# A change to a kernel

A Trainium2 kernel in raw Bass. Each change is traced through the code before it is run; then its result is given, and at the end why.

## The inputs

From the reference program:

~~~python
D_MODEL = 1024
BATCH = 1
SEQ = 512
DEPTH = 2
GRID_W = 64
Q_BLOCK = 128
N_BRANCHES = 4
BRANCH_WIDTH = 256
A_Q_HEADS = 4
A_KV_HEADS = 2
A_HEAD_DIM = 64
ROPE_THETA = 10000.0
SSM_HEADS = 4
SSM_HEAD_DIM = 64
SSM_GROUPS = 2
SSM_STATE = 128
SSM_CONV = 5
SSM_CHUNK = 128
DIFF_HEADS = 4
DIFF_QK_DIM = 32
DIFF_V_DIM = 64
REL_BUCKETS = 32
REL_MAX_DIST = 128
SGU_GROUPS = 4
SGU_GROUP_DIM = 64
SGU_CHUNK = 128
N_EXPERTS = 16
EC_CAPACITY = 2
D_FF_EXPERT = 1024
PLE_DIM = 256
EPS = 1e-6
IN_SIZES = (
    A_Q_HEADS * A_HEAD_DIM, A_KV_HEADS * A_HEAD_DIM, A_KV_HEADS * A_HEAD_DIM,
    SSM_HEADS * SSM_HEAD_DIM, SSM_HEADS * SSM_HEAD_DIM,
    SSM_GROUPS * SSM_STATE, SSM_GROUPS * SSM_STATE, SSM_HEADS, SSM_HEADS,
    DIFF_HEADS * 2 * DIFF_QK_DIM, DIFF_HEADS * 2 * DIFF_QK_DIM, DIFF_HEADS * DIFF_V_DIM,
    2 * SGU_GROUPS * SGU_GROUP_DIM,
)
IN_WIDTH = sum(IN_SIZES)
CONV_CH = SSM_HEADS * SSM_HEAD_DIM + 2 * SSM_GROUPS * SSM_STATE
N_MIXERS = 2
def setup_inputs(seed=0):
    out = dict(first_inputs(seed))
    for name, value in second_inputs(seed + 1).items():
        if name != "x":
            out[name + "_2"] = value
    return out
def setup_inputs(seed=0):
    import zlib
    import numpy as np
    out = dict(_drawn_inputs(seed))
    spreads = {}
    factors = {'g_qnorm': 6.839, 'g_knorm': 6.635, 'd_skip': 2.954, 'g_ple': 3.607, 'ffn_conv_b_2': 2.77}
    for name, (base, spread) in spreads.items():
        noise = np.random.default_rng([zlib.crc32(name.encode()), seed]).standard_normal(out[name].shape)
        drawn = base * np.exp(spread * noise) if base else spread * noise
        out[name] = __import__('jax').numpy.asarray(drawn.astype(out[name].dtype))
    for name, factor in factors.items():
        out[name] = (out[name] * factor).astype(out[name].dtype)
    return out
~~~

## The kernel

This version passes the check below. Parts that the changes do not touch are left out, as marked.

~~~python
import math
from contextlib import ExitStack, contextmanager
import concourse.bass as bass
import numpy as np
from concourse import mybir
F32 = mybir.dt.float32
F32R = mybir.dt.float32r
ALU = mybir.AluOpType
ACT = mybir.ActivationFunctionType
AXX = mybir.AxisListType.X
P = 128
S = 512
D = 1024
TB = S // P
KT = D // P
# ... lines 16 to 37 left out
    def __init__(self, nc, ctx, name):
        self.sem = ctx.enter_context(nc.semaphore(name))
        self.base = 0
        self.made = 0
    def inc(self):
        self.made += 1
        return self.sem, 1
# ... lines 45 to 47 left out
    def ge(self, n):
        return self.sem, self.base + n
# ... lines 50 to 52 left out
    def __init__(self, eng, done):
        self.eng, self.done = eng, done
# ... lines 55 to 58 left out
    def __init__(self, nc, ctx):
        self.nc, self.ctx, self.all, self.free = nc, ctx, {}, []
# ... lines 61 to 81 left out
    def __init__(self, srcs, groups, needs=None, pre_act=None, pre_dve=None):
        self.srcs, self.groups, self.needs, self.pre_act, self.pre_dve = srcs, groups, needs, pre_act, pre_dve
        self.elems = elements(srcs)
class Group:
    def __init__(self, steps, n, act=None, dve=None):
        self.steps, self.n, self.act, self.dve, self.needs, self.step_needs = steps, n, act, dve, None, {}
class Ring:
    def __init__(self, v, ctx, size, raw_slots, at=None):
        nc, sig = v.nc, v.sig
        def sb(name, i, dt):
            if at is None:
                return ctx.enter_context(nc.sbuf_tensor(v.name(f"{name}{i}"), [P, size], dt))
            n = {"w_raw": 0, "w_hi": raw_slots, "w_lo": raw_slots + 2}[name] + i
            return nc.alloc_sbuf_tensor_at(v.name(f"{name}{i}"), [P, size], dt, offset=at + n * size * 4)
        self.RAW = raw_slots
        self.raw = [sb("w_raw", i, F32) for i in range(raw_slots)]
        self.w_hi, self.w_lo = [sb("w_hi", i, F32R) for i in range(2)], [sb("w_lo", i, F32R) for i in range(2)]
        self.loaded = [sig(f"w_loaded{i}") for i in range(raw_slots)]
        self.hi_made, self.lo_made = sig("w_hi_made"), sig("w_lo_made")
        self.hi_start, self.lo_start = self.hi_made.made, self.lo_made.made
        self.tiles, self.due, self.elems, self.summed = 0, {}, {}, {}
        self.highs = self.rests = 0
# ... lines 104 to 113 left out
        for at, src in srcs:
# ... lines 115 to 134 left out
class Dense:
    def __init__(self, v, ctx, tiles, raw_slots=3, banks=None, at=None, ring=None, first_banks=()):
        self.v, self.tiles = v, tiles
        sig = v.sig
# ... lines 139 to 141 left out
        self.first, self.flat = [], []
# ... lines 143 to 146 left out
        summed = sig("group_summed")
# ... lines 148 to 150 left out
        self.bank, self.before, last_in = [], [], {}
# ... lines 152 to 176 left out
    def run(self, pool=None, after_load=None, side=None, lead=None, tail=None, following=()):
        v, tiles, first, flat, ring, n0 = self.v, self.tiles, self.first, self.flat, self.ring, self.n0
        act_n, dve_n, count = self.act_n, self.dve_n, len(self.tiles)
        nc, sig = v.nc, v.sig
        summed, act_took, dve_took = sig("group_summed"), sig("act_took"), sig("dve_took")
# ... lines 182 to 278 left out
        def raw_tile_by_rows(pe):
            n = lead.tile
            groups = [(self.bank[first[n] + i][:, 0:g.n], list(operands(n, g))) for i, g in enumerate(tiles[n].groups)]
# ... lines 282 to 309 left out
        def first_tile_by_rows(pe, n):
            groups = [(self.bank[first[n] + i][:, 0:g.n], list(operands(n, g))) for i, g in enumerate(tiles[n].groups)]
# ... lines 312 to 322 left out
            for kt in range(KT):
                pe.wait_ge(*lead.lo_done.ge(kt + 1))
                for out, steps in groups:
                    st, mv, of_w = steps[kt]
                    ins = pe.matmul(out, st[not of_w], mv[of_w], start=False, stop=(kt == KT - 1))
# ... lines 328 to 376 left out
        for k, bank in enumerate(self.bank):
            v.bank_taken[id(bank)] = [act_took.ge(act_n[k]), dve_took.ge(dve_n[k])]
        sig.stage_end()
class Norm:
    tile, raw, behind, low_weights_second = 0, False, 0, False
    def __init__(self, v, turn, gains, sq, dense=None, groups=None):
        def sig(name):
            return v.sig(f"{name}{turn}")
        self.v, self.gains, self.sq, self.bank = v, gains, sq, v.ps[7]
        self.squares, self.gathered, self.summed, self.rms, self.rstd, self.rows, self.scaled, self.hi_done, self.lo_done = (
            sig(n) for n in Norm.SIGNALS)
        self.squares_before, self.gathered_before = self.squares.made, self.gathered.made
        self.kt_of = {}
        if dense:
            took = v.sig("dve_took")
            self.kt_of = {k: kt for kt, k in enumerate(groups)}
            self.adds = [(took.sem, took.base + dense.dve_n[k]) for k in groups]
    SIGNALS = ("x_squares", "squares_gathered", "squares_summed", "rms_ready", "rstd_ready", "rstd_rows", "h_scaled", "norm_hi", "norm_lo")
    def added(self, kt):
        return self.adds[kt]
    def squared(self, n):
        return self.squares.sem, self.squares_before + n
    def gathered_to(self, n):
        return self.gathered.sem, self.gathered_before + n
    def square(self, act, kt):
        act.wait_ge(*self.added(kt))
        act.activation(self.sq[:, kt, :], self.v.x[:, kt, :], ACT.Square).then_inc(*self.squares.inc())
    def gather_squares(self, eng):
        for kt in range(1, 6):
# ... lines 406 to 411 left out
        for n, kt in enumerate((0, 6, 7)):
# ... lines 413 to 426 left out
        for tb in range(TB):
# ... lines 428 to 435 left out
        for kt in range(KT):
# ... lines 437 to 440 left out
        for kt in range(KT):
# ... lines 442 to 444 left out
        kt = self.kt_of.get(k)
# ... lines 446 to 469 left out
        for kt in range(KT):
# ... lines 471 to 475 left out
class RawNorm(Norm):
    raw = True
    def __init__(self, v, turn, gains, sq, dense, groups, at, rows_at, low_at=None):
        super().__init__(v, turn, gains, sq, dense, groups)
        self.raw_hi, self.raw_lo = (v.nc.alloc_sbuf_tensor_at(v.name(n), [P, KT, S], F32R, offset=to) for n, to in (("raw_hi", at), ("raw_lo", low_at or at + 16 * 1024)))
        self.rows_kept = v.nc.alloc_sbuf_tensor_at(v.name("rstd_rows_kept"), [P, S], F32, offset=rows_at)
        self.raw_high_done, self.raw_rest_done, self.raw_summed, self.rows_copied = (v.sig(f"{n}{turn}") for n in RawNorm.RAW_SIGNALS)
        self.raw_before = self.raw_high_done.made, self.raw_rest_done.made
# ... lines 484 to 499 left out
        kt = self.kt_of.get(k)
# ... lines 501 to 504 left out
        kt = self.kt_of.get(k)
# ... lines 506 to 508 left out
        for kt in range(first, end):
# ... lines 510 to 519 left out
        for tb in range(TB):
# ... lines 521 to 523 left out
        for kt in range(self.in_tail, KT):
            self.square(act, kt)
        for kt in range(self.in_tail, KT):
# ... lines 527 to 530 left out
        for kt in range(self.rests_in_tail, KT):
# ... lines 532 to 541 left out
    def scale_row(self, dve, kt):
        v = self.v
        dve.scalar_tensor_tensor(out=v.h_plain[:, kt, :], in0=v.x[:, kt, :], scalar=self.gains[:, kt:kt + 1], in1=self.rows_kept[:],
# ... lines 545 to 547 left out
        for kt in range(KT):
# ... lines 549 to 551 left out
    def scale_sums(self, dve):
        for i, out in enumerate(self.raw_groups):
            dve.wait_ge(*self.raw_summed.ge(i + 1))
            dve.tensor_tensor(out, out, self.rows_kept[:], ALU.mult).then_inc(*self.v.sig("group_summed").inc())
# ... lines 556 to 564 stand in the diff
    def logits(self, pe, kt):
        v = self.v
        for tb in range(TB):
            last = pe.matmul(v.ps[4][:, tb * 16:(tb + 1) * 16], v.x[:, kt, tb * P:(tb + 1) * P], v.w_router[:, kt, :],
                             start=(kt == 0 and tb == 0), stop=(kt == KT - 1 and tb == TB - 1))
        return last
    def tail_pe(self, pe, k):
        kt = self.kt_of.get(k)
        if kt == 1:
            pe.wait_ge(*self.gained.ge(1))
        if kt:
# ... lines 576 to 591 stand in the diff
        return self.loaded[kt // 2]
    def gather_squares(self, dve):
        for kt in range(1, KT):
            dve.wait_ge(*self.squared(kt + 1))
            if kt >= 2:
                dve.wait_ge(*self.gathered_to(kt - 1))
            dve.tensor_tensor(self.sq[:, 0, :], self.sq[:, 0, :], self.sq[:, kt, :], ALU.add).then_inc(*self.gathered.inc())
    def sums(self, pe):
        pe.wait_ge(*self.gathered_to(KT - 1))
        for tb in range(TB):
            last = pe.matmul(self.bank[:, tb:tb + 1], self.sq[:, 0, tb * P:(tb + 1) * P], self.v.ones[:, 0:1], start=(tb == 0), stop=(tb == TB - 1))
        last.then_inc(*self.summed.inc())
# ... lines 604 to 615 left out
class DoubleNorm(Norm):
    def __init__(self, v, turn, gains, sq, dense, groups):
        super().__init__(v, turn, gains, sq, dense, groups)
        self.second_sum, self.x_gained, self.pair_order = v.sig("second_sum"), v.sig("x_gained"), v.sig("double_norm_order")
    def part(self, pe, kt):
        pe.wait_ge(*self.squared(kt + 1))
        for tb in range(TB):
# ... lines 623 to 626 left out
        kt = self.kt_of.get(k)
# ... lines 628 to 660 left out
        for kt in kts:
# ... lines 662 to 666 left out
        kt = self.kt_of.get(k)
# ... lines 668 to 691 left out
    nc, sig = v.nc, v.sig
# ... lines 693 to 696 left out
        for kt in range(KT):
# ... lines 698 to 707 left out
        for kt in range(KT):
# ... lines 709 to 714 left out
def h_slices(v, kt, c0=0, n=S):
# ... lines 716 to 720 left out
def tokens_out(v, tb, cols, n, act=None, dve=None):
# ... lines 722 to 728 left out
def out_tiles(v, w, a_hi, a_lo, kts=KT, needs=None):
    tiles = []
    for c in range(D // 256):
        groups = [Group([((kt * 256 + b * P, P), (a_hi[:, kt, :], a_lo[:, kt, :])) for kt in range(kts)], S, None, add_to_x(v, 2 * c + b)) for b in range(2)]
        tiles.append(Tile([(0, w_rows(w, c * 256, 256, kt=kts))], groups, needs=needs if c == 0 else None))
    return tiles
def k_part_tile(v, w, g, halves, needs):
    groups = [Group([((b * D + kt * P, P), halves[b]) for b in range(2)], S, None, add_to_x(v, kt)) for kt in range(KT)]
    return Tile([(0, w_rows(w, 0, D, k0=g * 256, kt=2))], groups, needs=needs)
class SmallValues:
    def __init__(self, v, layer):
        self.v, self.layer = v, slice(layer, layer + 1)
        self.cols_loaded, self.prods, self.exps = v.sig("cols_loaded"), v.sig("lambda_sums"), v.sig("lambda_exps")
# ... lines 742 to 767 left out
        at = COLS["conv_w"][0]
# ... lines 769 to 776 left out
    nc, sig = v.nc, v.sig
# ... lines 778 to 781 left out
    v.rel_wide, onehot, table = place("rel_wide", [P, W], 84 * K), place("bucket_onehot", [32, W], 64 * K), place("rel_table", [32, P], 68 * K)
# ... lines 783 to 808 left out
        for kt in range(KT):
# ... lines 810 to 824 left out
    norm.rstd_made, v.constants_here = norm.rstd.own(), loaded.own()
    sig.stage_end()
class MixerWork:
# ... lines 828 to 832 left out
    def __init__(self, v):
        nc, sig = v.nc, v.sig
        K = 1024
        def place(name, shape, at, dt=F32):
            return nc.alloc_sbuf_tensor_at(v.name(name), shape, dt, offset=v.layer_base + at)
        self.v, self.sig = v, sig
# ... lines 839 to 846 left out
        self.gate = [place(f"gate{i}", [P, S], gate_at + 2 * K * i) for i in range(3)]
# ... lines 848 to 861 left out
        self.total = [place(f"total{i}", [P, 8], e_at + 32 * K + 64 * i + 32) for i in range(4)]
# ... lines 863 to 867 left out
        self.sq = [place("squares0", [P, S], 6 * K), place("squares1", [P, S], z_at), place("squares2", [P, S], z_at + 2 * K)]
        self.pair_sq = [self.sq[0], self.kf]
        self.x_tok, self.b_tok = place("x_tok", [P, TB, 256], e_at), place("b_tok", [P, TB, 256], e_at + 4 * K)
        at = e_at + 8 * K
# ... lines 872 to 924 left out
        for j, at in enumerate(self.SSM):
# ... lines 926 to 928 left out
        for j, at in enumerate(self.SSM):
# ... lines 930 to 942 left out
        for k, at in enumerate(self.CONV_GATE):
# ... lines 944 to 988 left out
        for j, at in enumerate(self.SSM):
# ... lines 990 to 1006 left out
        for u, (at, norm, _, _, _) in enumerate(self.DIFF):
            if at == slot:
                self.diff_maxima(dve, u)
        for u, (at, norm, _, _, _) in enumerate(self.DIFF):
            if norm == slot:
                self.diff_normalise(dve, u)
        for u, (at, norm, _, _, out) in enumerate(self.GQA):
# ... lines 1014 to 1038 left out
        for j, at in enumerate(self.SSM):
            if slot == at + 6:
                self.ssm_off(dve, j)
        for j, at in enumerate(self.SSM):
# ... lines 1043 to 1046 left out
        for j, at in enumerate(self.SSM):
# ... lines 1048 to 1054 left out
        sig = self.sig
# ... lines 1056 to 1075 left out
        summed, logs, rstd = (self.sig(name + s) for s in ("_summed", "_logs", "_rstd"))
# ... lines 1077 to 1309 left out
    def convolve(self, dve, k):
# ... lines 1311 to 1315 left out
        for j in range(1, 5):
            ins = dve.scalar_tensor_tensor(out=acc, in0=self.xbc[:, k, j:j + S], scalar=cw[:, 5 * k + j:5 * k + j + 1], in1=acc, op0=ALU.mult, op1=ALU.add)
# ... lines 1318 to 1406 left out
        at = 4 * d + 2 * g
# ... lines 1408 to 1454 left out
    def ssm_carry(self, dve, j):
# ... lines 1456 to 1461 left out
        for m in (1, 2):
            for i in range(2):
                at = 32 + self.chunks(d)[m] * 8 + 4 * d + 2 * g + i
                q = slice(i * 64, i * 64 + 64)
                ins = dve.scalar_tensor_tensor(out=prev[:, m, q], in0=prev[:, m - 1, q], scalar=self.decays[:, at:at + 1],
# ... lines 1467 to 1540 left out
def mixer(v, lead, turn):
    nc, sig, layer = v.nc, v.sig, v.layer
# ... lines 1543 to 1581 left out
    def merge(i, n, blk):
        def take(dve, ps):
            gate, acc = m.gate[i % 3][:], m.acc[:, blk, :]
# ... lines 1585 to 1595 left out
    for n in (3, 2, 0, 1):
        for blk in range(8):
            gate = features_out(v, 0, P, gate_tanh(i))
# ... lines 1599 to 1602 left out
    gate_groups = sum(len(t.groups) for t in tiles)
    gate_adds = sum(g.dve is not None for t in tiles for g in t.groups)
    tiles += out_tiles(v, v.io["w_out"][layer, :, :].rearrange("a k n -> (a k) n"), m.m_hi, m.m_lo, needs=None)
    loads = ExpertLoads(v)
    def side_loads(sp, n):
# ... lines 1608 to 1627 left out
        if first == 0:
            sp.wait_ge(*sig("group_summed").ge(gate_groups))
        if first >= 0:
            loads.issue(sp, first + 1)
        if first == 2:
            loads.issue(sp, 4)
    if layer.start == 0:
        v.small_values.wire(tiles, 2)
        tiles[1].pre_act = tiles[1].pre_dve = lambda eng: eng.wait_ge(*v.constants_here)
        tiles[1].needs = v.constants_here
    dense = Dense(v, None, tiles, banks=v.ps[0:2], ring=v.ring, first_banks=v.ps[5:7] if lead.raw else ())
    m.dense = dense
    tiles[-4].groups[0].needs = sig("dve_took").ge(gate_adds - 1)
# ... lines 1641 to 1647 stand in the diff
    return loads, after
def ple_first(v):
    w_ple = v.io["w_ple"][v.layer, :, :].rearrange("a k n -> (a k) n")
    return [[(0, w_rows(w_ple, 0, D, kt=2))], [(0, v.io["p_t"][v.layer, :, :].rearrange("a (k p) t -> p (a k) t", p=P))]]
class PleProducts:
    def __init__(self, v):
        self.v, self.ring = v, v.ring
        self.w, self.p = v.ring.tiles, v.ring.tiles + 1
        v.ring.tiles += 2
        self.summed, self.copied = v.sig("ple_product_summed"), v.sig("ple_product_copied")
        self.stored, self.loaded = v.sig("ple_product_stored"), v.sig("ple_product_loaded")
        self.all_summed, self.all_copied, self.all_stored = self.summed.ge(KT), self.copied.ge(KT), self.stored.ge(16 * KT)
        self.all_loaded = self.loaded.ge(16)
        for n in (self.w, self.p):
            self.ring.summed[n] = self.all_summed
        self.kept = v.nc.alloc_sbuf_tensor_at(v.name("ple_products_kept"), [P, KT, S], F32, offset=v.ring_base)
        self.out = v.nc.dram_tensor(v.name("ple_products_out"), [P, KT * S], F32, kind="Internal").ap()
        self.banks = [v.ps[i] for i in (0, 1, 2, 3, 6, 7, 0, 1)]
# ... lines 1666 to 1669 left out
    def product(self, pe, kt, bank_free=None):
# ... lines 1671 to 1688 left out
        for kt in range(KT):
# ... lines 1690 to 1701 left out
class ExpertLoads:
    NT, RING, EARLY = 12, 10, 5
    def __init__(self, v):
        self.v, self.ring = v, expert_ring(v)
        self.landed, self.first_landed = v.expert_landed, v.expert_first_landed
        self.first_tile = None
# ... lines 1708 to 1711 left out
    def issue(self, sp, g):
        v = self.v
        pair, n = divmod(g, self.NT)
        m, quarter = divmod(n, 4)
        w = v.io["w_exp_" + ("gate", "up", "down")[m]][v.layer, pair * 2:pair * 2 + 2, quarter * 256:(quarter + 1) * 256, :]
        s = self.landing(g)
        sp.dma_start(self.tile(g)[:].rearrange("p (e k) n -> p e (k n)", e=2), w.rearrange("a e (p k) n -> p (a e) (k n)", p=P)).then_inc(s.sem, 16)
# ... lines 1719 to 1721 left out
def moe(v, loads, norm, products, small):
    nc, sig = v.nc, v.sig
    NE, CAP = 16, 64
    NP = NE // 2
    NT, RING = loads.NT, loads.RING
# ... lines 1727 to 1732 left out
    with ctx:
        def sb(name, shape, dt=F32):
            return ctx.enter_context(nc.sbuf_tensor(v.name(name), shape, dt))
        if v.layer_base > nc.sbuf_base:
            sb("layer_alignment", [P, (v.layer_base - nc.sbuf_base) // 4])
        assert nc.sbuf_base == v.layer_base
        sb("expert_arena", [P, 4, 4 * D])
        xs = sb("xs", [P, TB, D])
# ... lines 1741 to 1747 stand in the diff
        first_at = nc.sbuf_base
        onehot_t = [sb(f"scatter{i}", [P, S], F32R) for i in range(2)]
# ... lines 1750 to 1753 left out
        loads.first_tile = nc.alloc_sbuf_tensor_at(v.name("expert_w_first"), [P, 4, D], F32, offset=first_at)
        assert nc.sbuf_base - first_at == 4 * D * 4
        aff_t, chosen = [xe[0:NE, 4 * i:4 * i + 4, :].rearrange("p k s -> p (k s)") for i in range(2)], onehot[0:NE, :, :].rearrange("p b s -> p (b s)")
        x_turned, xs_ready = sig("router_x_turned"), sig("xs_ready")
        logits, shifted, exped, normed, turned, t_copied, slots, slots_turned = (
            sig("router_logits"), sig("router_shifted"), sig("router_exp"), sig("affinity_ready"), sig("affinity_turned"),
# ... lines 1760 to 1769 stand in the diff
            return s.sem, base[s] + i * per[s] + n
        def scatter_bank(i, k):
            return v.ps[(6, 7, 1, 3, 1, 3, 6, 7)[k] if i < NP - 1 else 4 + k % 4]
# ... lines 1773 to 1783 stand in the diff
                loads.issue(sp, g)
            sp.wait_ge(*products.all_stored)
            loads.issue(sp, 8)
            for g in range(RING + 1, NP * NT):
                sp.wait_ge(*at(used, 0, g - RING + 1))
                loads.issue(sp, g)
            sp.wait_ge(*at(used, 0, NP * NT - 4))
            for n, srcs in enumerate(small.first):
                v.ring.load(sp, v.ring.tiles + n, srcs)
            sp.wait_ge(*at(used, 0, NP * NT - 1))
            products.load(sp, small.products)
        def vector_router(dve):
# ... lines 1796 to 1807 left out
            dve.tensor_tensor(aff[:], aff[:], few[:, 2, :].unsqueeze(2).to_broadcast([P, TB, NE]), ALU.mult).then_inc(*normed.inc())
# ... lines 1809 to 1815 left out
            order(dve.tensor_tensor_scan(other, chosen, v.ones[0:NE, 0:1].to_broadcast([NE, S]), 0.0, ALU.add, ALU.mult))
            dve.tensor_tensor(chosen, chosen, other, ALU.mult).then_inc(*slots.inc())
            dve.wait_ge(*slots_turned.ge(1))
# ... lines 1819 to 1851 stand in the diff
                ps, part = v.ps[6 + h][:].rearrange("p (k s) -> p k s", s=P), slice(4 * h, 4 * h + 4)
                dve.tensor_scalar(ye_hi[:, part, :], ps, weight[i % 2][:], None, ALU.mult).then_inc(y_high.sem, 1)
                dve.wait_ge(*at(y_high, i, h + 1))
                dve.scalar_tensor_tensor(out=ye_lo[:, part, :], in0=ps, scalar=weight[i % 2][:], in1=ye_hi[:, part, :].bitcast(F32),
                                         op0=ALU.mult, op1=ALU.subtract).then_inc(y_ready.sem, 1)
        def scalar_router(act):
            norm.square(act, KT - 1)
            products.high(act)
            norm.root(act)
            act.activation(v.unused[:], v.ones[:, 0:TB], ACT.Exp)
            act.wait_ge(*shifted.ge(1))
            act.activation(aff[:], lg[:], ACT.Exp).then_inc(*exped.inc())
            act.wait_ge(*turned.ge(1))
            act.activation(aff_t[0], v.ps[5][0:NE, :], ACT.Copy).then_inc(*t_copied.inc())
            for kt in range(KT):
                products.keep(act, kt)
            act.wait_ge(*norm.rstd.ge(1))
            for n in range(8):
                h, tb = divmod(n, TB)
                act.wait_ge(*x_turned.ge(n + 1))
                act.activation(in_blocks(xs[:, tb, h * S:(h + 1) * S]), apart(x_bank(n)), ACT.Copy, scale=v.rstd[:, tb:tb + 1]).then_inc(*xs_ready.inc())
        def scalar_pick_rows(act, i, q):
            act.wait_ge(*at(gathered, i, q + 1))
            for j in range(4):
# ... lines 1876 to 1884 stand in the diff
        def scalar_pair(act, i):
            for h in range(2):
                act.wait_ge(*(at(front, i, 1) if h == 0 else at(used, i, 4)))
                act.activation(in_blocks(act_sb[:, h, :]), apart(v.ps[2 * h]), ACT.Silu).then_inc(g_act.sem, 1)
            for h in range(2):
# ... lines 1890 to 1897 stand in the diff
            def turn(n):
                h, tb = divmod(n, TB)
# ... lines 1900 to 1903 left out
            pe.wait_ge(*norm.added(KT - 1))
            norm.logits(pe, KT - 1).then_inc(*logits.inc())
            norm.sums(pe)
            products.product(pe, 0)
            pe.wait_ge(*normed.ge(1))
            for tb in range(TB):
                last = pe.transpose(v.ps[5][0:NE, tb * P:(tb + 1) * P], aff[:, tb, :], v.ident[:])
# ... lines 1911 to 1913 left out
            for n in range(8):
                turn(n)
# ... lines 1916 to 1918 left out
            last.then_inc(*slots_turned.inc())
        def tensor_gather(pe, i, q):
# ... lines 1921 to 1927 stand in the diff
                kt = q * 4 + j
                for tb in range(TB):
# ... lines 1930 to 1943 stand in the diff
                for j in range(2):
                    for ee in range(2):
# ... lines 1946 to 1949 left out
            if m == 1 and kh == 1:
                for q in quarters:
                    pe.wait_ge(*loads.here(i * NT + 4 * m + q))
# ... lines 1953 to 1957 left out
            else:
                for q in quarters:
                    pe.wait_ge(*loads.here(i * NT + 4 * m + q))
                    mm = products(0, q)
                    if q == 3:
                        mm.then_inc(front.sem, 1)
                    products(1, q).then_inc(used.sem, 1)
        def tensor_turn_hidden(pe, i, h):
            pe.wait_ge(*at(h_ready, i, h + 1))
            for j in range(4):
                last = pe.transpose(v.ps[2 * h][:, j * P:(j + 1) * P], act_sb[:, h, j * P:(j + 1) * P], v.ident[:])
            last.then_inc(h_turned.sem, 1)
# ... lines 1970 to 1977 stand in the diff
                pe.matmul(scatter_bank(i, k)[:], ye_lo[:, k, :], onehot_t[i % 2][:], start=False, stop=True).then_inc(sc_sum.sem, 1)
        def tensor_pair(pe, i):
            gates, ups, downs = (v.ps[0], v.ps[2]), (v.ps[1], v.ps[3]), (v.ps[6], v.ps[7])
            if i == 0:
                pe.wait_ge(*products.all_copied)
            pe.wait_ge(*at(xe_taken, i, 1))
# ... lines 1984 to 1991 stand in the diff
                tensor_scatter(pe, i - 1, range(4, 8))
                pe.wait_ge(*at(sc_taken, i - 1, 6))
            tensor_weights(pe, i, 1, 0, xe, ups)
            tensor_weights(pe, i, 1, 1, xe, ups)
            for h in range(2):
                tensor_turn_hidden(pe, i, h)
                if i + 1 < NP:
                    tensor_gather(pe, i + 1, h)
            if i >= 1:
# ... lines 2001 to 2015 stand in the diff
        def _(act):
# ... lines 2017 to 2023 stand in the diff
            small.first_high(act)
        @block.tensor
        def _(pe):
# ... lines 2027 to 2029 left out
            for i in range(NP):
                tensor_pair(pe, i)
        for s, n in per.items():
            s.made += NP * n
        loads.first_landed.made += 16
        for i, s in enumerate(loads.landed):
# ... lines 2036 to 2042 stand in the diff
    def __init__(self, v, turn, products):
        K = 1024
        super().__init__(v, turn, v.gain("g_ple"), v.h_plain, None, None, v.layer_base + 4 * K, v.layer_base + 68 * K, v.layer_base + 48 * K)
        self.products, self.kept = v.nc.alloc_sbuf_tensor_at(v.name("p_products"), [P, KT, S], F32, offset=v.layer_base + 32 * K), products
        self.late_gathered = v.sig("late_squares_gathered")
        w_gate = v.io["w_ple_gate"][v.layer, :, :].rearrange("a k n -> (a k) n")
        self.first = [[(0, w_rows(w_gate, c * 256, 256))] for c in range(2)]
    def added(self, kt):
        raise NotImplementedError
# ... lines 2052 to 2057 left out
        for kt in (4, 6):
# ... lines 2059 to 2063 left out
        for n, kt in enumerate((0, 4)):
# ... lines 2065 to 2072 left out
        for kt in range(KT):
            self.raw_high(act, kt)
        for kt in range(KT):
# ... lines 2076 to 2081 left out
        for kt in range(KT):
# ... lines 2083 to 2096 left out
def ple(v, lead, turn, following, next_norm):
    nc, sig, layer = v.nc, v.sig, v.layer
    def place(name, shape, at):
        return nc.alloc_sbuf_tensor_at(v.name(name), shape, F32, offset=v.layer_base + at * 1024)
    products, sq = lead.products, place("ple_squares", [P, KT, S], 50)
    gate = [place(f"ple_gate{i}", [P, S], 20 + 2 * i) for i in range(3)]
# ... lines 2103 to 2115 left out
    dense = Dense(v, None, tiles, banks=v.ps[0:7], ring=v.ring)
    after = next_norm(sq, dense, range(KT))
    loads = late_values(v)
    if v.next_small:
        v.next_small.wire(tiles, 1)
        loads = v.next_small.load_at
    dense.run(lead=lead, tail=after, following=following, after_load=loads)
# ... lines 2123 to 2125 left out
def ffn(v, layer, lead, following, next_norm):
    nc, sig = v.nc, v.sig
# ... lines 2128 to 2131 left out
    with ExitStack() as ctx:
        def sb(name, dt=F32):
            return ctx.enter_context(nc.sbuf_tensor(v.name(name), [P, S], dt))
# ... lines 2135 to 2201 left out
        dense = Dense(v, None, tiles, banks=v.ps[0:7], ring=v.ring, first_banks=v.ps[3:5])
        after = next_norm(v.h_plain, dense, range(len(dense.flat) - KT, len(dense.flat)))
        dense.run(lead=lead, tail=after, following=following)
        return after
class ForgettingAttention:
    def __init__(self, v, ctx, dense_done):
        nc, sig = v.nc, v.sig
        def sb(name, shape, dt=F32):
            return ctx.enter_context(nc.sbuf_tensor(v.name(name), shape, dt))
        self.v, self.dense_done = v, dense_done
        two = range(2)
        self.q, self.k = [[sb(f"{n}_fox{i}", [P, 2, S]) for i in two] for n in "qk"]
        self.val = [sb(f"v_fox{i}", [P, TB, 256]) for i in two]
        self.all_rows = sb("minus_c", [P, 8, S])
        self.rows = [self.all_rows[:, 4 * i:4 * i + 4, :] for i in two]
        self.probs = [[sb(f"probs{i}{j}", [P, S]) for j in two] for i in range(3)]
        self.turned = [[sb(f"probs_t{i}{j}", [P, TB, P]) for j in two] for i in two]
        self.ident_r, self.mask_r = sb("identity_r", [P, P], F32R), sb("causal_mask_r", [P, P], F32R)
        self.o_hi, self.o_lo = sb("o_hi", [P, KT, S], F32R), sb("o_lo", [P, KT, S], F32R)
        self.nmax, self.total = [[sb(f"{n}{i}", [P, 4]) for i in range(3)] for n in ("nmax", "total")]
        self.s_ps, self.t_ps, self.o_ps = v.ps[3:5], v.ps[5:7], v.ps[7]
        (self.scored, self.maxed, self.exped, self.normed, self.probs_turned, self.copied, self.pv_done, self.hi_taken, self.lo_taken,
         self.rows_in, self.order) = (
            sig(n) for n in ("scores_ready", "max_ready", "exp_ready", "probs_ready", "probs_turned", "turned_copied", "pv_done",
                             "heads_hi_taken", "heads_lo_taken", "forget_rows_in", "side_dve_order"))
        self.units = []
        for g in range(4):
            for i in range(8):
                at, far = (9 + 8 * g + i, 1) if g < 3 else (33 + 2 * i, 2)
                self.units.append((g, i // 4, i % 4, at, far))
# ... lines 2232 to 2298 left out
    def turn(self, pe, u):
# ... lines 2300 to 2335 left out
def fox(v, lead, following, next_norm):
    nc, sig = v.nc, v.sig
# ... lines 2338 to 2341 left out
    with ExitStack() as ctx:
# ... lines 2343 to 2385 left out
        def gain(kts):
            return lambda dve: lead.gain_x(dve, kts)
# ... lines 2388 to 2407 left out
        dense = Dense(v, None, tiles, banks=v.ps[0:3], ring=v.ring, first_banks=v.ps[3:5])
        after = next_norm(v.h_plain, dense, range(len(dense.flat) - KT, len(dense.flat)))
        dense.run(after_load=forget_rows, side=a, lead=lead, tail=after, following=following)
        return after
class GatedRecurrence:
    C, NCH = 64, 8
    def __init__(self, v, ctx, dense_done):
        nc, sig = v.nc, v.sig
        def sb(name, shape, dt=F32):
            return ctx.enter_context(nc.sbuf_tensor(v.name(name), shape, dt))
        self.v, self.dense_done = v, dense_done
        two = range(2)
        self.work = sb("hgrn_work", [P, 8, S])
        self.q, self.f, self.b_sum = self.work[:, 0:2, :], self.work[:, 2:4, :], self.work[:, 4:6, :]
        self.o = self.work[:, 6:8, :]
        self.iv, self.gate = [sb(f"i_hgrn{i}", [P, TB, 256]) for i in two], [sb(f"hgrn_gate{i}", [P, 2, S]) for i in two]
        self.eb, self.enb, self.eend = [[sb(f"{n}{i}", [P, S]) for i in two] for n in ("exp_b", "exp_nb", "exp_end")]
        self.ks_t, self.masked = [sb(f"k_state_t{i}", [P, TB, P]) for i in two], [sb(f"a_masked{i}", [P, TB, P]) for i in two]
        self.state = [sb(f"state{i}", [P, self.NCH, P]) for i in two]
        self.rs = [sb(f"rs{i}", [P, S]) for i in two]
        self.o_hi, self.o_lo = sb("o_hi", [P, KT, S], F32R), sb("o_lo", [P, KT, S], F32R)
        self.decay, self.lb, self.gain = sb("chunk_decays", [P, 2, self.NCH]), sb("lower_bound", [P, 4, 8]), sb("gain_half", [P, 8])
        self.kt_ps, self.a_ps, self.u_ps, self.o_ps = v.ps[3], v.ps[4], v.ps[5:7], v.ps[7]
        (self.log_ok, self.b_ok, self.e_ok, self.ops_ok, self.a_ok, self.m_ok, self.kt_ok, self.ktc_ok, self.u_ok, self.st_ok, self.o_ok,
         self.oc_ok, self.sum_ok, self.ln_ok, self.rstd_ok, self.scaled, self.hi_taken, self.lo_taken, self.order_sig) = (
            sig(n) for n in ("logf_ready", "b_ready", "exps_ready", "operands_ready", "a_summed", "a_masked", "k_state_turned", "k_state_copied",
                             "updates_summed", "states_ready", "o_summed", "o_taken", "o_squares_summed", "o_logs", "o_rstd", "o_scaled",
                             "heads_hi_taken", "heads_lo_taken", "side_dve_order"))
# ... lines 2436 to 2537 left out
        for tb in range(TB):
# ... lines 2539 to 2541 left out
        for tb in range(TB):
# ... lines 2543 to 2588 left out
        for tb in range(TB):
# ... lines 2590 to 2626 left out
    nc, sig = v.nc, v.sig
# ... lines 2628 to 2676 left out
        dense = Dense(v, None, tiles, banks=v.ps[0:3], ring=v.ring, first_banks=v.ps[5:7])
        after = next_norm(v.h_plain, dense, range(len(dense.flat) - KT, len(dense.flat)))
        dense.run(side=r, lead=lead, tail=after, following=following)
        return after
def program(nc, io, out):
# ... lines 2682 to 2689 left out
    with ctx:
        v.sig = Signals(nc, ctx)
        def sb(n, shape, dt=F32):
            return ctx.enter_context(nc.sbuf_tensor(n, shape, dt))
        v.ps = [ctx.enter_context(nc.psum_tensor(f"bank{i}", [P, S], F32)) for i in range(8)]
        v.x = sb("x", [P, KT, S])
        v.iota64, v.eps = sb("iota64", [P, 64]), sb("eps", [P, 1])
# ... lines 2697 to 2722 left out
        with nc.Block() as v.block:
            with first:
                def sb1(n, shape):
                    return first.enter_context(nc.sbuf_tensor(n, shape, F32))
# ... lines 2727 to 2866 left out
~~~

## The check

Each version is built for the chip and then run in the instruction-level simulator with its race detector on. The run must end, and the outputs must be finite and agree with the reference within bounds. A version can fail by a data race, a semaphore race, a deadlock, NaN or inf, wrong values, a read of memory that it has not written, or a refusal by the build. The simulator fills memory that was never written with NaN and refuses most reads of bytes that still belong to an earlier tile. The race detector takes semaphore waits and drains, with what follows from them, as order. Queue order serves between TensorE's matmuls and transposes, except in the row-tile case below; on another engine it does not order a compute instruction's write after an earlier compute instruction's read, whatever the distance. It also counts as data races, when nothing orders them, two engines on one PSUM bank and 32-partition quadrant, reads included; two matmuls from different row tiles of one tiling mode into one bank and quadrant; and two Pool instructions in which different Q7 cores both read or both write the same 16 partitions, the cores being counted from each operand's start partition. A wait on an engine's compute instruction covers its earlier compute instructions. Most reads of SBUF or PSUM bytes last written under another tensor's name are refused, padding included.

## Change 1, to the kernel above

~~~diff
--- before.py
+++ after.py
@@ -556,9 +556,16 @@
 class RawFeatureNorm(RawNorm):
     behind, in_tail, rests_in_tail, gathered_in_tail, sums_row, spread_row = 1, 7, 6, 7, 5, 7
 class RouterNorm(Norm):
-    def __init__(self, v, turn, gains, sq, dense, groups):
-        super().__init__(v, turn, gains, sq, dense, groups)
-        self.gained = v.sig("router_gained")
+    def __init__(self, v, turn, gains, buffers, dense, groups):
+        super().__init__(v, turn, gains, None, dense, groups)
+        self.gained, self.buffers = v.sig("router_gained"), buffers
+    def square_of(self, kt):
+        return self.buffers[0 if kt == 0 else 1 + (kt - 1) % 2]
+    def square(self, act, kt):
+        act.wait_ge(*self.added(kt))
+        if kt >= 3:
+            act.wait_ge(*self.gathered_to(kt - 2))
+        act.activation(self.square_of(kt)[:], self.v.x[:, kt, :], ACT.Square).then_inc(*self.squares.inc())
     def gain_router(self, dve):
         v = self.v
         dve.tensor_tensor(v.w_router[:], v.w_router[:], self.gains.unsqueeze(2).to_broadcast([P, KT, 16]), ALU.mult).then_inc(*self.gained.inc())
@@ -576,16 +583,17 @@
             pe.wait_ge(*self.added(kt - 1))
             self.logits(pe, kt - 1)
     def gather_squares(self, eng):
+        total = self.square_of(0)[:]
         for kt in range(1, 7):
             eng.wait_ge(*self.squared(kt + 1))
             if kt >= 2:
                 eng.wait_ge(*self.gathered_to(kt - 1))
-            eng.tensor_tensor(self.sq[:, 0, :], self.sq[:, 0, :], self.sq[:, kt, :], ALU.add).then_inc(*self.gathered.inc())
+            eng.tensor_tensor(total, total, self.square_of(kt)[:], ALU.add).then_inc(*self.gathered.inc())
     def sums(self, pe):
         for n, kt in enumerate((0, 7)):
             pe.wait_ge(*(self.squared(kt + 1) if n else self.gathered_to(6)))
             for tb in range(TB):
-                last = pe.matmul(self.bank[:, tb:tb + 1], self.sq[:, kt, tb * P:(tb + 1) * P], self.v.ones[:, 0:1], start=(n == 0 and tb == 0), stop=(n == 1 and tb == TB - 1))
+                last = pe.matmul(self.bank[:, tb:tb + 1], self.square_of(kt)[:, tb * P:(tb + 1) * P], self.v.ones[:, 0:1], start=(n == 0 and tb == 0), stop=(n == 1 and tb == TB - 1))
         last.then_inc(*self.summed.inc())
 class StartNorm(Norm):
     def added(self, kt):
@@ -1641,7 +1649,8 @@
     tiles[-4].groups[0].step_needs[KT - 1] = sig("dve_took").ge(gate_adds)
     for t, n in ((11, 3), (19, 2), (27, 0), (35, 1)):
         tiles[t].groups[1].needs = {3: sig("sgu_lo"), 2: sig("diff_lo"), 0: sig("gqa_taken"), 1: sig("y_lo")}[n].ge(2)
-    after = RouterNorm(v, turn, v.gain("g_moe"), v.h_plain, dense, range(len(dense.flat) - KT, len(dense.flat)))
+    loads.gates_done, loads.merges_done = sig("group_summed").ge(gate_groups), sig("dve_took").ge(gate_adds)
+    after = RouterNorm(v, turn, v.gain("g_moe"), m.gate, dense, range(len(dense.flat) - KT, len(dense.flat)))
     tiles[6].pre_dve = after.gain_router
     dense.run(after_load=side_loads, side=m, pool=m.pool, lead=lead, tail=after, following=ple_first(v))
     loads.mixer_products = sig("group_summed").own()
@@ -1741,7 +1750,8 @@
         lg, aff, slot_tok = (sb(n, [P, TB, NE]) for n in ("router_logit", "affinity", "slot_tok"))
         few = sb("softmax_few", [P, 3, TB])
         best = sb("best8", [NE, 8])
-        onehot, affp = sb("gather", [P, TB, P]), sb("affinity_pair", [P, TB, 2])
+        onehot = sb("gather", [P, TB, P])
+        sb("gather_alignment", [P, 8])
         weight = [sb(f"slot_weight{i}", [P, 1]) for i in range(2)]
         xe = sb("gathered", [P, KT, P])
         sb("first_alignment", [P, (-nc.sbuf_base % 512) // 4])
@@ -1760,10 +1770,10 @@
             sig("affinity_t_copied"), sig("slots_ready"), sig("slots_turned"))
         used, front = sig("expert_w_used"), sig("expert_front_half")
         oh, gathered, xe_taken = sig("onehot_made"), sig("rows_gathered"), sig("rows_taken")
-        oh_turned, oh_t_ready, w_sum, w_ready = sig("onehot_turned"), sig("onehot_t_ready"), sig("slot_weight_sum"), sig("slot_weight_ready")
+        oh_weighed, oh_turned, oh_t_ready, w_ready = sig("onehot_weighed"), sig("onehot_turned"), sig("onehot_t_ready"), sig("slot_weight_ready")
         g_act, h_ready, h_turned, h_taken = sig("gate_silu"), sig("hidden_ready"), sig("hidden_turned"), sig("hidden_t_ready")
         y_high, y_ready, sc_sum, sc_taken = sig("expert_out_high"), sig("expert_out_ready"), sig("scatter_sum"), sig("scatter_added")
-        per = {used: NT, front: 3, oh: 1, gathered: 2, xe_taken: 2, oh_turned: 1, oh_t_ready: 1, w_sum: 1, w_ready: 1, g_act: 2, h_ready: 2,
+        per = {used: NT, front: 3, oh: 1, gathered: 2, xe_taken: 2, oh_weighed: 1, oh_turned: 1, oh_t_ready: 1, w_ready: 1, g_act: 2, h_ready: 2,
                h_turned: 2, h_taken: 2, y_high: 2, y_ready: 2, sc_sum: 8, sc_taken: 8}
         base = {s: s.base for s in per}
         def at(s, i, n):
@@ -1773,11 +1783,12 @@
         block = v.block
         @block.sync
         def _(sp):
+            sp.wait_ge(*loads.merges_done)
+            loads.issue(sp, 6)
+            sp.wait_ge(*loads.gates_done)
+            loads.issue(sp, 7)
             sp.wait_ge(*loads.mixer_products)
-            for g in (0, 6, 7):
-                if g == 7:
-                    sp.wait_ge(*norm.summed.ge(1))
-                loads.issue(sp, g)
+            loads.issue(sp, 0)
             products.store(sp)
             sp.wait_ge(*products.all_summed)
             for g in (9, 10):
@@ -1819,33 +1830,45 @@
             order(dve.tensor_copy(slot_tok[:], v.ps[4][:, 0:TB * NE].rearrange("p (b e) -> p b e", e=NE)))
         def vector_pick(dve, i):
             if i >= 1:
-                dve.wait_ge(*at(w_sum, i - 1, 1))
+                dve.wait_ge(*at(oh_turned, i - 1, 1))
             for e in range(2):
                 n = 2 * i + e
-                dve.tensor_tensor(onehot[:, :, e * 64:(e + 1) * 64], v.iota64[:].unsqueeze(1).to_broadcast([P, TB, 64]),
-                                  slot_tok[:, :, n:n + 1].to_broadcast([P, TB, 64]), ALU.is_equal)
-            dve.tensor_copy(affp[:], aff[:, :, 2 * i:2 * i + 2]).then_inc(oh.sem, 1)
+                ins = dve.tensor_tensor(onehot[:, :, e * 64:(e + 1) * 64], v.iota64[:].unsqueeze(1).to_broadcast([P, TB, 64]),
+                                        slot_tok[:, :, n:n + 1].to_broadcast([P, TB, 64]), ALU.is_equal)
+            ins.then_inc(oh.sem, 1)
+        def vector_weigh(dve, i):
+            dve.wait_ge(*at(gathered, i, 2))
+            dve.wait_ge(*at(oh, i, 1))
+            for e in range(2):
+                part, n = onehot[:, :, e * 64:(e + 1) * 64], 2 * i + e
+                ins = dve.tensor_tensor(part, part, aff[:, :, n:n + 1].to_broadcast([P, TB, 64]), ALU.mult)
+            ins.then_inc(oh_weighed.sem, 1)
         def vector_weight(dve, i):
-            dve.wait_ge(*at(w_sum, i, 1))
-            dve.tensor_copy(weight[i % 2][0:64, :], v.ps[5][0:64, 0:1])
-            dve.tensor_copy(weight[i % 2][64:128, :], v.ps[5][64:128, 1:2]).then_inc(w_ready.sem, 1)
-        def vector_add(dve, i):
-            for k in range(8):
+            dve.wait_ge(*at(oh_turned, i, 1))
+            if i >= 2:
+                dve.wait_ge(*at(sc_sum, i - 2, 8))
+            dve.tensor_scalar(onehot_t[i % 2][:], v.ps[4][:], 0.0, None, ALU.is_gt).then_inc(oh_t_ready.sem, 1)
+            dve.tensor_reduce(weight[i % 2][:], v.ps[4][:], AXX, ALU.add).then_inc(w_ready.sem, 1)
+        def vector_add(dve, i, ks):
+            for k in ks:
                 dve.wait_ge(*at(sc_sum, i, k + 1))
                 xt = v.x[:, k, :]
                 dve.tensor_tensor(xt, xt, scatter_bank(i, k)[:], ALU.add).then_inc(sc_taken.sem, 1)
         def vector_pair(dve, i):
+            if i >= 1:
+                vector_add(dve, i - 1, range(0, 4))
+            vector_weight(dve, i)
             if i + 1 < NP:
                 vector_pick(dve, i + 1)
             if i >= 1:
-                vector_add(dve, i - 1)
+                vector_add(dve, i - 1, range(4, 8))
             for h in range(2):
                 dve.wait_ge(*at(g_act, i, h + 1))
                 dve.wait_ge(*(at(front, i, 2) if h == 0 else at(used, i, 8)))
                 rows = in_blocks(act_sb[:, h, :])
                 dve.tensor_tensor(rows, rows, apart(v.ps[2 * h + 1]), ALU.mult).then_inc(h_ready.sem, 1)
             if i + 1 < NP:
-                vector_weight(dve, i + 1)
+                vector_weigh(dve, i + 1)
             dve.wait_ge(*at(w_ready, i, 1))
             for h in range(2):
                 dve.wait_ge(*(at(front, i, 3) if h == 0 else at(used, i, NT)))
@@ -1876,9 +1899,6 @@
                 kt = q * 4 + j
                 last = act.activation(xe[:, kt, :], v.ps[4 + q][:, j * P:(j + 1) * P], ACT.Copy, scale=g_rows[:, kt:kt + 1])
             last.then_inc(xe_taken.sem, 1)
-        def scalar_pick_scatter(act, i):
-            act.wait_ge(*at(oh_turned, i, 1))
-            act.activation(onehot_t[i % 2][:], v.ps[4][:], ACT.Copy).then_inc(oh_t_ready.sem, 1)
         def scalar_turned(act, i, h):
             act.wait_ge(*at(h_turned, i, h + 1))
             act.activation(hid_t[:, h * 4:(h + 1) * 4, :], v.ps[2 * h][:].rearrange("p (k s) -> p k s", s=P), ACT.Copy).then_inc(h_taken.sem, 1)
@@ -1890,8 +1910,6 @@
                 scalar_turned(act, i, h)
                 if i + 1 < NP:
                     scalar_pick_rows(act, i + 1, h)
-            if i + 1 < NP:
-                scalar_pick_scatter(act, i + 1)
         def x_bank(n):
             return (v.ps[2], v.ps[3], v.ps[6], v.ps[0], v.ps[1])[n % 5]
         def tensor_router(pe):
@@ -1921,7 +1939,7 @@
             if q == 0:
                 pe.wait_ge(*at(oh, i, 1))
             if i >= 1:
-                pe.wait_ge(*(at(w_ready, i - 1, 1) if q else at(oh_t_ready, i - 1, 1)))
+                pe.wait_ge(*at(w_ready, i - 1, 1))
             else:
                 pe.wait_ge(*xs_ready.ge(TB * (q + 1)))
             for j in range(4):
@@ -1930,14 +1948,10 @@
                     last = pe.matmul(v.ps[4 + q][:, j * P:(j + 1) * P], xs[:, tb, kt * P:(kt + 1) * P], onehot[:, tb, :], start=(tb == 0), stop=(tb == TB - 1))
             last.then_inc(gathered.sem, 1)
         def tensor_pick_scatter(pe, i):
-            pe.wait_ge(*at(xe_taken, i, 1))
+            pe.wait_ge(*at(oh_weighed, i, 1))
             for tb in range(TB):
                 last = pe.transpose(v.ps[4][:, tb * P:(tb + 1) * P], onehot[:, tb, :], v.ident[:])
             last.then_inc(oh_turned.sem, 1)
-            pe.wait_ge(*at(xe_taken, i, 2))
-            for tb in range(TB):
-                last = pe.matmul(v.ps[5][:, 0:2], onehot[:, tb, :], affp[:, tb, :], start=(tb == 0), stop=(tb == TB - 1))
-            last.then_inc(w_sum.sem, 1)
         def tensor_weights(pe, i, m, kh, lhs, banks):
             def products(h, q):
                 w = loads.tile(i * NT + 4 * m + q)
@@ -1970,8 +1984,10 @@
         def tensor_scatter(pe, i, ks):
             if 0 in ks:
                 pe.wait_ge(*at(oh_t_ready, i, 1))
-                pe.wait_ge(*at(y_ready, i, 2))
+            pe.wait_ge(*at(y_ready, i, 1 if i == NP - 1 and 0 in ks else 2))
             for k in ks:
+                if k == 4:
+                    pe.wait_ge(*at(y_ready, i, 2))
                 if k >= 4:
                     pe.wait_ge(*at(sc_taken, i, k - 3 if i == NP - 1 else (3, 4, 1, 2)[k - 4]))
                 pe.matmul(scatter_bank(i, k)[:], ye_hi[:, k, :], onehot_t[i % 2][:], start=True, stop=False)
@@ -1984,8 +2000,7 @@
             tensor_weights(pe, i, 0, 0, xe, gates)
             if i >= 1:
                 tensor_scatter(pe, i - 1, range(0, 4))
-            else:
-                tensor_pick_scatter(pe, 0)
+            tensor_pick_scatter(pe, i)
             pe.wait_ge(*at(xe_taken, i, 2))
             tensor_weights(pe, i, 0, 1, xe, gates)
             if i >= 1:
@@ -2001,15 +2016,13 @@
                 pe.wait_ge(*at(sc_taken, i - 1, 8))
             pe.wait_ge(*at(h_taken, i, 1))
             tensor_weights(pe, i, 2, 0, hid_t, downs)
-            if i + 1 < NP:
-                tensor_pick_scatter(pe, i + 1)
             pe.wait_ge(*at(h_taken, i, 2))
             tensor_weights(pe, i, 2, 1, hid_t, downs)
         @block.vector
         def _(dve):
             vector_router(dve)
             vector_pick(dve, 0)
-            vector_weight(dve, 0)
+            vector_weigh(dve, 0)
             for i in range(NP):
                 vector_pair(dve, i)
         @block.scalar
@@ -2017,7 +2030,6 @@
             scalar_router(act)
             for q in range(2):
                 scalar_pick_rows(act, 0, q)
-            scalar_pick_scatter(act, 0)
             for i in range(NP):
                 scalar_pair(act, i)
             small.root_table(act)
@@ -2036,7 +2048,7 @@
             s.made += 16 * len(range(i + 1, NP * NT, RING))
         small.added = lambda kt: at(sc_taken, NP - 1, kt + 1)
         small.scatter = lambda pe: tensor_scatter(pe, NP - 1, range(8))
-        small.add = lambda dve: vector_add(dve, NP - 1)
+        small.add = lambda dve: vector_add(dve, NP - 1, range(8))
     sig.stage_end()
 class PleStart(RawNorm):
     low_weights_second, sums_row, spread_row = True, KT + 6, KT + 7
~~~

### Trace

1. The diff in order:
- `RouterNorm`: squares move from `v.h_plain` to three [P, S] buffers, slots 0, 1 and 2. `square`, `gather_squares` and `sums` follow.
- `mixer`: `gates_done` and `merges_done` are recorded, and `m.gate` becomes the square buffers.
- `moe` space: `affp` gives way to `gather_alignment` [P, 8].
- Signals: `w_sum` goes and `oh_weighed` comes, 1 per pair.
- SP: loads 6 and 7 move before load 0, with new waits.
- DVE: `vector_weigh` is new, `vector_weight` now reads bank 4 and makes `onehot_t`, and `vector_add` is split.
- ACT: `scalar_pick_scatter` is removed.
- PE: the gather wait, the `tensor_pick_scatter` wait and place, and the `y_ready` waits of `tensor_scatter`.

2. Squares. `square_of` gives kt 0 to slot 0, kt 1, 3, 5, 7 to slot 1, and kt 2, 4, 6 to slot 2. Does kt=3 overwrite slot 1 while kt=1 is being added? It waits `gathered_to(1)`, which is the add of kt=1. kt=5 waits for 3, and kt=7 waits for 5, the last reader of slot 1. kt=6 waits for 4. `sums` reads slot 0 after `gathered_to(6)` and slot 1 after `squared(8)`. The first write of a gate buffer waits `added(kt)`, a DVE count that follows the merges reading `m.gate`. Slot reuse closes. The engine that gathers, `gate_at` and the slot addresses of the expert loads are in left-out lines, so their overlap cannot be settled.

3. SP loads. `merges_done` and `gates_done` are absolute tuples made before `stage_end`, the same counts as already used in `side_loads` and `step_needs`. Both are reached before `mixer_products`, so no wait is circular. Each of loads 0, 6 and 7 is still issued once, and the landing totals stay.

4. Space. `affp` was [P, TB, 2], 8 fp32 or 32 bytes. `gather_alignment` [P, 8] is also 32 bytes, so `first_at` does not move. The first-tile region starts with `onehot_t`. Can `onehot_t[0]` be written while tile 0 is still read? The write waits `oh_turned(0)`, issued on PE after `tensor_weights(pe, i, 0, 0, xe, gates)`, which consumed tile 0. The Trainium skill's PSUM and TensorE pages say that matmuls start and complete in program order. This closes.

5. `vector_weigh(i)` multiplies `onehot` in place. Its reader is the gather, covered by `at(gathered, i, 2)`, and its own writer is covered by `at(oh, i, 1)`. The next pick waits `oh_turned(i-1)`, which itself followed `oh_weighed(i-1)`. Both hazards close with semaphores, not with DVE queue order.

6. `vector_weight(i)`. Bank 4 row s holds one affinity at its token and zeros elsewhere, so the row sum is the old weight and `is_gt` 0.0 gives the old one-hot. A selected affinity of zero would contribute zero either way. VectorE may read PSUM, and each instruction has one PSUM input. The output `onehot_t` is F32R as before. Reuse for i=2: `weight[0]` was last read by `ye_lo` of pair 0. The wait `at(sc_sum, 0, 8)` follows PE's wait on `y_ready(0, 2)`, so write after read is ordered. The same wait covers `onehot_t[0]`.

7. Bank 4 over a middle pair, i=3. PE first waits `xe_taken(3, 1)`, so ACT has left bank 4. Then it transposes into it, and DVE reads it after `oh_turned(3)`. Gather q=0 of pair 4 writes bank 4 after `w_ready(3)`, made by the second DVE reader and covering the first. Bank 5 for q=1 was released by `xe_taken(3, 2)`. This closes.

8. Deadlock over i=3. DVE: adds 0..3 of pair 2, weight(3), pick(4), adds 4..7, the h products, weigh(4), then y(3). PE: gates kh 0, scatter 2 k=0..3, turn(3), gates kh 1, scatter k=4..7, ups, hidden turns with gather(4), downs. weight(3) needs only turn(3), and turn(3) needs weigh(3) from the pair before. weigh(4) needs gather(4), whose needs (`oh(4)`, `w_ready(3)`) precede it on DVE. y(3) needs the downs, which need no later DVE work. At i=0, weigh(0) runs before the loop and needs the gathers of pair 0, fed by the earlier pick(0). No cycle appears.

9. `tensor_scatter`. The new line is `pe.wait_ge(*at(y_ready, i, 1 if i == NP - 1 and 0 in ks else 2))`. The loop calls reach only i-1 up to 6, so they wait for 2 at once. The last pair goes through `small.scatter`, with i=7 and `range(8)`: it waits for 1, and for 2 only `if k == 4`. Are k=0..3 safe after one half? Their operands are `ye_hi[:, 0:4]` and `ye_lo[:, 0:4]`, the h=0 half, complete at `y_ready(7, 1)`. `onehot_t[1]` is complete at `oh_t_ready(7, 1)`. The operands close.

10. Output banks for those steps: `4 + k % 4` gives 4, 5, 6, 7 for k=0, 1, 2, 3. Bank 4 was last read by weight(7), before the `w_ready` wait on DVE ahead of y. Bank 6 is read by DVE for h=0 (`ps = v.ps[6 + h]`), finished at `y_ready(7, 1)`. Bank 7 is read for h=1, by `tensor_scalar` and `scalar_tensor_tensor`. Both reads come after `y_ready(7, 1)` in DVE's program, and only the second of them makes `y_ready(7, 2)`.

11. Is anything else between? For k=3, `k >= 4` is false, so there is no `sc_taken` wait, and `k == 4` comes later. The matmul into `v.ps[7]` with `start=True` therefore has, of the `y_ready` waits, only `y_ready(7, 1)` before it. The Trainium skill's PSUM page says that TensorE writing and VectorE reading one bank and quadrant at once collide and the reads come out wrong. It would also overwrite the down product that h=1 still needs. Before the change, the wait for 2 stood ahead of every k. The call site of `small.scatter` is left out, and a wait there could in principle cover it, but nothing printed supplies one.

12. Weighing. Slot reuse of the squares, in-place weighing, bank 4 and the pair order all close on printed semaphores. The one open order is the last pair's k=3 scatter into bank 7 against DVE's h=1 reads of bank 7. A detector working from waits would report it on any schedule, before values are compared. The forecast is a data race on a PSUM bank.

Verdict before the run: it fails with a data race (chance of passing: 8 in 100).

### Result

The version failed with a data race.

~~~text
PsumBankConflict: PSUM bank conflict (core 0): DVE READ(bank7) and the earlier PE WRITE(bank7) both use PSUM bank 7, partitions 0-31, and nothing orders them: the earlier instruction is PE instruction #3597 and engine DVE is only synchronized with PE instructions through #3589.
Prior Instruction I-7290 :  PE Matmult out=[dt.float32@bank7_set:[[512, 128], [1, 512]]] in=[dt.float32r@scatter1_1_set:[[512, 128], [1, 512]], dt.float32r@expert_out_lo_1_4587_set+384:[[1024, 128], [1, 128]]] start_tensor_calc=False stop_tensor_calc=True tile_size=(128, 128) tile_position=(0, 0)  update:S[ssm_b_copied]++1
Current Instruction I-5170 : DVE TensorScalarPtr wait:S[sgu_mixed]>=98 out=[dt.float32r@expert_out_hi_1_set+512:[[1024, 128], [1, 512]]] in=[dt.float32@bank7_set:[[512, 128], [1, 512]], dt.float32@slot_weight1_1_set:[[1, 128], [1, 1]]] op0=AluOpType.mult reverse0=False op1=AluOpType.bypass reverse1=False apply_transpose=False is_tensor_scalar_addr=False is_scalar_tensor_tensor=False is_tensor_tensor_scan=False negate_second_output=False  update:S[decays_ready]++1
~~~

## Trying a fix

Steps 10 and 11 found it. Output offset 512 in `expert_out_hi` is h=1's `tensor_scalar`; PE #3597 reads `expert_out_lo` at 384, so k=3, beyond #3589. The `k == 4` wait is one step late: only k=3 needs bank 7, so wait there.

~~~diff
--- before.py
+++ after.py
@@ -1987,5 +1987,5 @@
             pe.wait_ge(*at(y_ready, i, 1 if i == NP - 1 and 0 in ks else 2))
             for k in ks:
-                if k == 4:
+                if k == 3:
                     pe.wait_ge(*at(y_ready, i, 2))
                 if k >= 4:
~~~

The last pair now waits for `y_ready` 2 before k=3, after both h=1 reads of bank 7. Steps 0 to 2 use banks 4, 5 and 6 and the finished half; steps 4 to 7 follow the wait in PE order. DVE makes `y_ready` without needing these scatters, so no deadlock arises, and no count changes. The risk left is a hidden overlap of the gate buffers with expert loads, or another fault resting on left-out lines. Chance of passing: 85 in 100.

The patched version passed the check.

The run confirms that waiting before k=3 cures the fault; the patched version was not run on a chip. It keeps the early start for k=0 to 2 and gives up only that of k=3. The cause's "only k=3 needs bank 7" is too wide: k=7 writes bank 7 too, and k=3 is the only such step before the old wait. No hunk was proven alone.

## Why change 1 failed

The deciding rule, in the check and the Trainium skill's PSUM page, is that a TensorE write and a VectorE read may not share a bank and quadrant unordered. Before the change, the wait for the second `y_ready` stood ahead of every k. A chip could give wrong results: that page has colliding reads return wrong data, and the `start=True` matmul could overwrite the down product (not run).

The trace in hindsight. Steps 9 to 11 decided it, and they hold. Step 8's "weight(3) needs only turn(3)" leaves out the wait `at(sc_sum, i - 2, 8)`, which DVE has already met in the adds of the pair before, so its verdict stands. Step 11's doubt that the left-out call of `small.scatter` might hold another wait is settled: the message finds nothing ordering the pair. Step 2 left the engine that gathers and the slot addresses open, and step 3's count of one issue per load rests on `side_loads`, which is partly left out; the patched version carries both hunks unchanged, so neither fails this check there.

To carry over. When a wait on a two-half result is split so that consumers start after the first half, check for each step the PSUM bank it writes as well as the operands it reads: the bank may still hold the other half.
